# A change to a kernel

A Trainium2 kernel in Tile for eight cores. Each change is traced through the code before it is run; then its result is given, and at the end why.

## The inputs

From the reference program:

~~~python
D_MODEL = 4096
BATCH = 1
SEQ = 256
DEPTH = 1
CTX_LEN = 256
GRID_W = 64
MIX_WIDTH = D_MODEL
RET_WIDTH = MIX_WIDTH // 2
CONV_WIDTH = MIX_WIDTH - RET_WIDTH
RET_HEADS = 8
RET_HEAD_DIM = RET_WIDTH // RET_HEADS
RET_CHUNK = 128
CONV_KERNEL = 31
ROPE_BASE = 10000.0
NORM_EPS = 1e-6
IN_COLS = 4 * RET_WIDTH + 3 * CONV_WIDTH
kernel_name = "hymba_retention_conformer_dit_block"
_drawn_inputs = setup_float32
def setup_float32(seed: int = 0) -> dict:
    key = jax.random.key(0)
    ks = jax.random.split(key, 18)
    f32 = jnp.float32
    nrm = lambda k, s: jax.random.normal(k, s, f32)
    base_decay = jnp.log1p(-(2.0 ** (-5.0 - jnp.arange(RET_HEADS, dtype=f32))))
    return {
        "x": nrm(ks[0], (BATCH, SEQ, D_MODEL)),
        "c": nrm(ks[1], (BATCH, D_MODEL)),
        "ctx": nrm(ks[2], (BATCH, CTX_LEN, D_MODEL)),
        "c_ctx": nrm(ks[3], (D_MODEL,)),
        "ada_w": nrm(ks[4], (DEPTH, D_MODEL, 3 * D_MODEL)) * (0.5 * D_MODEL ** -0.5),
        "ada_b": 0.01 * nrm(ks[5], (DEPTH, 3 * D_MODEL)),
        "pre_norm_g": 1.0 + 0.05 * nrm(ks[6], (DEPTH, D_MODEL)),
        "post_norm_g": 1.0 + 0.05 * nrm(ks[7], (DEPTH, D_MODEL)),
        "w_in": nrm(ks[8], (DEPTH, D_MODEL, IN_COLS)) * (D_MODEL ** -0.5),
        "ret_log_decay_fwd": base_decay[None, :] * (1.0 + 0.1 * nrm(ks[9], (DEPTH, RET_HEADS))),
        "ret_log_decay_bwd": base_decay[None, :] * (1.0 + 0.1 * nrm(ks[10], (DEPTH, RET_HEADS))),
        "ret_gn_g": 1.0 + 0.05 * nrm(ks[11], (DEPTH, RET_WIDTH)),
        "conv_dw_w": nrm(ks[12], (DEPTH, CONV_KERNEL, CONV_WIDTH)) * (CONV_KERNEL ** -0.5),
        "conv_dw_b": 0.01 * nrm(ks[13], (DEPTH, CONV_WIDTH)),
        "conv_ln_g": 1.0 + 0.05 * nrm(ks[14], (DEPTH, CONV_WIDTH)),
        "conv_ln_b": 0.01 * nrm(ks[15], (DEPTH, CONV_WIDTH)),
        "w_out": nrm(ks[16], (DEPTH, MIX_WIDTH, D_MODEL)) * (MIX_WIDTH ** -0.5),
    }
def setup_float32(seed=0):
    import zlib
    import numpy as np
    out = dict(_drawn_inputs(seed))
    spreads = {}
    factors = {'ada_b': 4.012,
     'post_norm_g': 3.779,
     'ret_gn_g': 4.552,
     'conv_dw_b': 8.0,
     'conv_ln_g': 6.079,
     'conv_ln_b': 61.407}
    for name, (base, spread) in spreads.items():
        noise = np.random.default_rng([zlib.crc32(name.encode()), seed]).standard_normal(out[name].shape)
        drawn = base * np.exp(spread * noise) if base else spread * noise
        out[name] = __import__('jax').numpy.asarray(drawn.astype(out[name].dtype))
    for name, factor in factors.items():
        out[name] = (out[name] * factor).astype(out[name].dtype)
    return out
def setup_inputs():
    return {k: jnp.asarray(v).astype(jnp.bfloat16) for k, v in setup_float32(0).items()}
~~~

## The kernel

This version passes the check below.

~~~python
import math
import ml_dtypes
import numpy as np
from concourse import bass, mybir
from concourse.libnrt import PhysicalAddress, get_dma_mask_from_physical, logical_to_physical_core_id
F32 = mybir.dt.float32
BF16 = mybir.dt.bfloat16
Alu = mybir.AluOpType
Act = mybir.ActivationFunctionType
EPS = 1e-6
GROUPS = [list(range(8))]
S8 = ("core_a", "core_b", "hbm")
C_COS, C_SIN = 0, 512
C_N = 1024
C1_N = 136
C0_SELV, C0_SEL4, C0_SEL32 = 0, 2, 6
C0_N = 10
def input_shard_spec():
    return {
        "ret_log_decay_fwd": (None, S8),
        "ret_log_decay_bwd": (None, S8),
        "ret_gn_g": (None, S8),
        "conv_dw_w": (None, None, S8),
        "conv_dw_b": (None, S8),
        "conv_ln_g": (None, S8),
        "conv_ln_b": (None, S8),
        "c": (None, S8),
        "c_ctx": (S8,),
        "ada_w": (None, S8, None),
        "w_out": (None, None, S8),
        "post_norm_g": (None, S8),
    }
def _const_tables():
    z = np.zeros((128, C0_N), np.float32)
    z[0:32, C0_SELV] = 1.0
    z[32:64, C0_SELV + 1] = 1.0
    for R in range(8):
        for g in range(2):
            z[2 * R + g, C0_SEL4 + g] = 1.0
        for j in range(4):
            z[4 * R + j, C0_SEL32 + j] = 1.0 / 2048
    inv = (10000.0 ** (-np.arange(64, dtype=np.float32) / 64)).astype(np.float32)
    ang = inv[:, None] * np.concatenate([np.arange(4), np.arange(64)]).astype(np.float32)[None, :]
    cs, sn = np.cos(ang), np.sin(ang)
    t = np.concatenate([np.concatenate([cs, cs], 0), np.concatenate([sn, -sn], 0)], 1)
    return z.astype(ml_dtypes.bfloat16), t.astype(ml_dtypes.bfloat16)
def kernel(tc, ins, outs):
    from contextlib import ExitStack
    with ExitStack() as es:
        _body(tc, ins, outs, es)
def _body(tc, ins, outs, es):
    nc = tc.nc
    ve, ac, pe, gp, sy = nc.vector, nc.scalar, nc.tensor, nc.gpsimd, nc.sync
    out = outs[0]
    x = ins["x"][0].rearrange("(t p) (c r n) -> t p c r n", p=128, c=4, r=8)
    ctx = ins["ctx"][0].rearrange("(t p) (c r n) -> t p c r n", p=128, c=4, r=8)
    ada_w = ins["ada_w"][0].rearrange("(kt p) n -> p kt n", p=128)
    ada_b = ins["ada_b"][0]
    w_in = ins["w_in"][0].rearrange("(kt p) n -> p kt n", p=128)
    w_out = ins["w_out"][0].rearrange("(kt p) n -> p kt n", p=128)
    crow = ins["c"][0].rearrange("(r f) -> r f", f=128)
    ccrow = ins["c_ctx"].rearrange("(r f) -> r f", f=128)
    c0t, c1t = _const_tables()
    c0_d = nc.inline_tensor(c0t, name="consts_a")
    c1_d = nc.inline_tensor(c1t, name="consts_b")
    P = lambda name, bufs=1: es.enter_context(tc.tile_pool(name=name, bufs=bufs))
    pp = P("persist")
    blkp = P("blkp", 19)
    hp = P("hp", 4)
    ep = P("ep", 2)
    tmp = P("tmp", 2)
    latep = P("latep", 4)
    psA = es.enter_context(tc.psum_pool(name="psA", bufs=5))
    psB = es.enter_context(tc.psum_pool(name="psB", bufs=3))
    def T(shape, dt, name):
        return pp.tile(shape, dt, name=name)
    def L(shape, dt, name):
        return latep.tile(shape, dt, name=name, tag="l2k")
    def psb(shape, dt, name):
        return psB.tile(shape, dt, name=name, tag="psB")
    cst0 = T([128, C0_N], BF16, "cst0")
    v2 = T([8, 128], BF16, "v2")
    vb = T([12, 128], BF16, "vb")
    ac.dma_start(v2[0:4, :], crow)
    ac.dma_start(v2[4:8, :], ccrow)
    DEPTH = 4
    issued, gates = [], []
    def after(ld, ins):
        tc.add_manual_dep(ld.ins, ins.ins.name,
                          mybir.DependencyInfo(mybir.DependencyClass.Sync, mybir.DependencyReason.DATA))
    def bulk(ld):
        if len(issued) >= DEPTH:
            after(ld, issued[-DEPTH])
        for g in gates:
            after(ld, g[0])
            g[1] -= 1
        gates[:] = [g for g in gates if g[1]]
        issued.append(ld)
    def hold(i, n=DEPTH):
        gates.append([i, n])
    def blk_halves(view):
        t = blkp.tile([128, 2048], BF16, name="blk", tag="blk")
        a = view.shape[1]
        v = t[:].rearrange("p (a b) -> p a b", a=a)
        def load(i, eng=sy):
            s = slice(i * a // 2, (i + 1) * a // 2)
            ld = eng.dma_start(v[:, s], view[:, s])
            bulk(ld)
            return ld
        return v, load
    def blk(view):
        v, load = blk_halves(view)
        load(0)
        load(1)
        return v
    def ada_view(c, t, h):
        base = 4096 * t + 1024 * c + 512 * h
        return ada_w[:, :, base:base + 512]
    def load_ada(c, t, h):
        return blk(ada_view(c, t, h))
    def w_view(j, kb):
        return w_in[:, 8 * kb:8 * kb + 8, bass.ds(pid[0] * 256 + 2048 * j, 256)]
    def load_w(j, kb):
        W[j, kb] = blk(w_view(j, kb))
    W, ada, pid = {}, {}, []
    xs = T([128, 4, 512], BF16, "xs")
    def load_x(src, g0):
        for t in range(1 if g0 else 2):
            load_xt(src, g0, t)
    def load_xt(src, g0, t):
        return sy.dma_start(xs[:, g0 + t, :].rearrange("p (c r n) -> p c r n", c=4, r=1), src[t][:, :, bass.ds(pid[0], 1), :])
    def load_x1():
        after(load_xt(ctx, 2, 1), x_gate[0])
    x_gate = [None]
    ada[0] = {}
    ada[0][0, 0] = load_ada(0, 0, 0)
    ada[0][0, 1], load_a = blk_halves(ada_view(0, 0, 1))
    load_a(0, ac)
    ac.dma_start(cst0[:], c0_d[:, :])
    pid.append(sy.partition_id())
    load_x(x, 0)
    load_a(1)
    pgr = T([1, 512], BF16, "pgr")
    lgr = T([1, 2], BF16, "lgr")
    ada[0][1, 0] = load_ada(0, 1, 0)
    brow = ada_b.rearrange("(t c r f) -> t c r f", t=3, c=4, r=8)
    for t in range(2):
        sy.dma_start(vb[4 * t:4 + 4 * t, :].rearrange("c (r f) -> c r f", r=1), brow[t][:, bass.ds(pid[0], 1), :])
    sy.dma_start(vb[8:12, :].rearrange("c (r f) -> c r f", r=1),
                 ins["pre_norm_g"][0].rearrange("(c r f) -> c r f", c=4, r=8)[:, bass.ds(pid[0], 1), :])
    sy.dma_start(pgr[:], ins["post_norm_g"][:, :])
    ada[0][1, 1] = load_ada(0, 1, 1)
    sy.dma_start(lgr[:, 0:1], ins["ret_log_decay_fwd"][:, :])
    ORD0 = (4, 1, 2, 5, 6, 3, 0)
    ORD = (1, 2, 4, 5, 6, 3, 0)
    load_w(4, 0)
    sy.dma_start(lgr[:, 1:2], ins["ret_log_decay_bwd"][:, :])
    cst = T([128, C_N], BF16, "cst")
    cst1 = T([128, C1_N], BF16, "cst1")
    v3 = T([128, 256], BF16, "v3")
    pgs = T([128, 512], BF16, "pgs")
    Gg = T([128, 512], BF16, "Gg")
    D = T([128, 256], F32, "D")
    gp.iota(D[:], [[1, 256]], base=0, channel_multiplier=-1, allow_small_or_imprecise_dtypes=True)
    identb = T([128, 128], BF16, "identb")
    identF = T([128, 128], F32, "identF")
    ident, identf = identb[:], identF[:]
    selv = cst0[:, C0_SELV:C0_SELV + 2]
    cosT = cst[:, C_COS:C_COS + 512]
    sinT = cst[:, C_SIN:C_SIN + 512]
    H = [hp.tile([128, 8, 512], BF16, name="H", tag="h") for _ in range(4)]
    G = [T([128, 256], BF16, f"G{c}") for c in range(4)]
    sG2 = [T([128, 128], F32, f"sG2{v}") for v in range(2)]
    rowz = T([128, 131], BF16, "rowz")
    for t in sG2 + G:
        ve.memset(t[:], 0.0)
    cc_cm = tc.collective(replica_groups=GROUPS, sems=14,
                          shared_outs=[g[0:16, :] for g in sG2] + [g[0:64, :] for g in G] + [h[:] for h in H])
    cc = cc_cm.__enter__()
    s_h = [cc.sems[0:2], cc.sems[11:13], cc.sems[2:4], (cc.sems[4], cc.sems[13])]
    s_ss = cc.sems[5:7]
    s_a = cc.sems[7:11]
    ms = tc.manual_schedule(engines={mybir.EngineType.PE})
    ms.__enter__()
    ms2 = tc.manual_schedule(engines={mybir.EngineType.DVE, mybir.EngineType.Activation})
    ms2.__enter__()
    ve.tensor_single_scalar(ident, D[:, 0:128], 0.0, Alu.is_equal)
    ve.tensor_single_scalar(identf, D[:, 0:128], 0.0, Alu.is_equal)
    pv = psb([128, 8], BF16, "pv")
    pe.transpose(pv[:], v2[:], ident[0:8, 0:8])
    csM = T([128, 4, 32], BF16, "csM")
    ve.memset(csM[:], 0.0)
    ac.activation(csM[:, :, 0:2], pv[:].rearrange("p (v k) -> p k v", v=2), Act.Silu)
    bT = T([128, 12], F32, "bT")
    def bias_t():
        pvb = psb([128, 12], BF16, "pvb")
        x_gate[0] = pe.transpose(pvb[:], vb[:], ident[0:12, 0:12])
        ve.tensor_copy(bT[:], pvb[:])
        ve.tensor_scalar_add(bT[:, 4:8], bT[:, 4:8], 1.0)
    cf = T([128, C0_N], F32, "cf")
    ve.tensor_copy(cf[:], cst0[:])
    mhalf = T([128, 2], F32, "mhalf")
    ve.memset(mhalf[:], -0.5)
    epst = T([128, 1], F32, "epst")
    ve.memset(epst[:], EPS)
    onesw = T([128, 512], BF16, "onesw")
    ve.memset(onesw[:], 1.0)
    ones = onesw[:, 0:128]
    for t in (v3, Gg, rowz):
        ve.memset(t[:], 0.0)
    ve.memset(rowz[:, 3:4], 1.0)
    onesf = T([128, 128], F32, "onesf")
    ve.memset(onesf[:], 1.0)
    def stats(v):
        ss = tmp.tile([128, 2], F32, name="ss", tag="ss")
        for g in range(2):
            junk = tmp.tile([128, 512], BF16, name="junk", tag="qb")
            ac.activation(junk[:], xs[:, 2 * v + g, :], Act.Square, accum_out=ss[:, g:g + 1])
        pst2 = psb([2, 128], F32, "pst2")
        pe.matmul(pst2[:], lhsT=ss[:], rhs=identf, start=True, stop=True)
        sr2 = tmp.tile([2, 128], F32, name="sr2", tag="sr2")
        st = ac.copy(sr2[:], pst2[:])
        inc = cc.remote_dma_broadcast_einops(sG2[v][0:16, :], sr2[:], remote_sem=s_ss[v], repeat="R p f -> S (R p) f")
        cc.wait_inc(s_ss[v], inc, acquire=[sG2[v][0:16, :]])
        return st
    warm_ps = psA.tile([128, 512], F32, name="warm_ps", tag="psA")
    def pe_busy(n, wide=128):
        for _ in range(n):
            pe.matmul(warm_ps[:, 0:wide], lhsT=ones, rhs=onesw[:, 0:wide], start=True, stop=True)
    stats(0)
    warm = T([128, 1], F32, "warm")
    ac.activation(warm[:], epst[:], Act.Sqrt)
    last_e = [None]
    Es = {}
    def ada_mm(c, part=None):
        if not part:
            Es[c] = ep.tile([128, 8, 2, 128], BF16, name="E", tag="E")
        E = Es[c]
        for n, (t, h) in enumerate(((0, 0), (0, 1), (1, 0), (1, 1))):
            if part is not None and n // 2 != part:
                continue
            ps = psb([128, 4, 128], F32, "psada") if n < 2 or part else psA.tile([128, 4, 128], F32, name="psada", tag="psA")
            for k in range(4):
                pe.matmul(ps[32 * k:32 * k + 32, :, :], lhsT=csM[:, k, :], rhs=ada[c][t, h][:, k, :],
                          start=True, stop=True, tile_position=(0, 32 * k))
            if h == 0:
                ac.copy(E[:, 0:4, t, :], ps[:])
            else:
                last_e[0] = ve.tensor_copy(E[:, 4:8, t, :], ps[:])
        if part == 0:
            return
        inc = 0
        Ev = E[:].rearrange("p s t q -> p s (t q)")
        for v in range(2):
            inc += cc.remote_dma_broadcast_einops(G[c][32 * v:32 * v + 32, :], Ev[v::32], remote_sem=s_a[c],
                                                  rearrange="R j S f -> S (R j) f")
        cc.wait_inc(s_a[c], inc, acquire=[G[c][0:64, :]])
    xT = T([128, 4, 512], BF16, "xT")
    def x_norm(v):
        p4 = psb([128, 2], F32, "p4")
        pe.matmul(p4[:], lhsT=sG2[v][:], rhs=cf[:, C0_SEL4:C0_SEL4 + 2], start=True, stop=True)
        rs4 = tmp.tile([128, 2], F32, name="rs4", tag="rs4")
        ac.activation(rs4[:], p4[:], Act.Sqrt, bias=epst[:], scale=1.0 / 4096)
        ve.reciprocal(rs4[:], rs4[:])
        for g in range(2):
            ve.tensor_scalar_mul(xs[:, 2 * v + g, :], xs[:, 2 * v + g, :], rs4[:, g:g + 1])
    def x_transpose(v):
        ps = psb([128, 4, 256], BF16, "pstr")
        for c in range(4):
            for g in range(2):
                pe.transpose(ps[:, c, 128 * g:128 * g + 128], xs[:, 2 * v + g, 128 * c:128 * c + 128], ident)
        ve.tensor_copy(xT[:, 0, 256 * v:256 * v + 256], ps[:, 0, :])
        ac.copy(xT[:, 1:4, 256 * v:256 * v + 256], ps[:, 1:4, :])
    def fold(c):
        ps = psb([128, 2, 2], F32, "psfold")
        for t in range(2):
            pe.matmul(ps[:, t, :], lhsT=G[c][:, 128 * t:128 * t + 128], rhs=selv, start=True, stop=True)
        AS = T([128, 2, 2], F32, f"AS{c}")
        ve.tensor_scalar(AS[:, 1, :], ps[:, 1, :], bT[:, 4 + c:5 + c], bT[:, 8 + c:9 + c], Alu.add, Alu.mult)
        ve.tensor_scalar_add(AS[:, 0, :], ps[:, 0, :], bT[:, c:c + 1])
        hl = tmp.tile([128, 512], BF16, name="hl", tag="hl")
        def mod(v):
            s = slice(256 * v, 256 * v + 256)
            return ve.tensor_scalar(hl[:, s], xT[:, c, s], AS[:, 1, v:v + 1], AS[:, 0, v:v + 1], Alu.mult, Alu.add)
        def send(v):
            sm = s_h[c][v]
            s = slice(256 * v, 256 * v + 256)
            inc = cc.remote_dma_broadcast_einops(H[c][:, :, s], hl[:, s], remote_sem=sm, repeat="R p f -> S p R f")
            cc.wait_inc(sm, inc, acquire=[H[c][:, :, s]])
        if c:
            mod(0)
            send(0)
            mod(1)
            send(1)
        return mod, send
    acc = {g: T([128, 512], F32, f"acc{g}") for g in (0, 1, 2, 3, 4, 5, 6, "kc", "vc")}
    def proj(g, kb, mid=None):
        j = {"kc": 1, "vc": 2}.get(g, g)
        c0 = 256 if g in ("kc", "vc") else 0
        ps = psA.tile([128, 512], F32, name="psp", tag="psA")
        wt, ht = W[j, kb], H[kb]
        for h in range(2):
            if h and mid:
                mid()
            o = ps[:, 256 * h:256 * h + 256]
            for k in range(8):
                if j in (2, 3):
                    pe.matmul(o, lhsT=ht[:, k, c0 + 128 * h:c0 + 128 * h + 128], rhs=wt[:, k, :], start=k == 0, stop=k == 7)
                else:
                    pe.matmul(o, lhsT=wt[:, k, 128 * h:128 * h + 128], rhs=ht[:, k, c0:c0 + 256], start=k == 0, stop=k == 7)
        return ps
    GORD0 = (4, 1, 2, 5, "kc", "vc", 6, 3, 0)
    GORD = (1, 2, "kc", "vc", 4, 5, 6, 3, 0)
    W[ORD0[1], 0], load_a = blk_halves(w_view(ORD0[1], 0))
    load_x(ctx, 2)
    load_a(0)
    ada_mm(0, 0)
    x_norm(0)
    ada_mm(0, 1)
    bias_t()
    load_x1()
    x_transpose(0)
    pe_busy(7)
    hold(last_e[0], 1)
    load_a(1)
    mod, send = fold(0)
    hold(mod(0), 1)
    load_w(ORD0[2], 0)
    send(0)
    def tables_a():
        pv3 = psb([128, 2, 128], BF16, "pv3")
        for b in range(2):
            pe.transpose(pv3[:, b, :], v3[:, 128 * b:128 * (b + 1)], ident)
        ve.tensor_copy(v3T[:], pv3[:, :, 0:35])
        ve.memset(wch[:], 0.0)
        ve.tensor_scalar_mul(wch[:, :, 0:31], v3T[:, :, 0:31], 0.5)
    v3T = T([128, 2, 35], F32, "v3T")
    wch = T([128, 2, 32], BF16, "wch")
    lgf = T([128, 2], F32, "lgf")
    mask = T([128, 4, 256], F32, "mask")
    ln16 = T([128, 1], F32, "ln16")
    bfb = T([128, 2], F32, "bfb")
    nlgb = T([128, 1], F32, "nlgb")
    ve.memset(ln16[:], -math.log(16.0))
    D2 = T([128, 256], F32, "D2")
    gp.iota(D2[:], [[-1, 256]], base=0, channel_multiplier=1, allow_small_or_imprecise_dtypes=True)
    mt = lambda jt, n: xs[:, 2 * jt + n // 2, 256 * (n % 2):256 * (n % 2) + 256]
    def mask_dist(jt):
        ve.tensor_scalar(mt(jt, 0), D[:], -128.0 * jt, 0.0, Alu.add, Alu.max)
        ve.tensor_scalar(mt(jt, 1), D2[:], 128.0 * jt, 0.0, Alu.add, Alu.max)
        ve.tensor_scalar_add(mt(jt, 2), D[:], -128.0 * jt)
        ve.tensor_scalar(mt(jt, 3), D[:], 128.0 * jt, 1.0 / 16.0, Alu.not_equal, Alu.mult)
        if jt == 0:
            ve.tensor_scalar(bfb[:], lgf[:], 256.0, -math.log(16.0), Alu.mult, Alu.add)
            ve.tensor_scalar_mul(nlgb[:], lgf[:, 1:2], -1.0)
    me = {}
    def mask_exp(jt):
        ac.activation(mask[:, jt], mt(jt, 0), Act.Exp, bias=ln16[:], scale=lgf[:, 0:1])
        ac.activation(mask[:, 2 + jt], mt(jt, 2), Act.Exp, bias=bfb[:, 0:1], scale=lgf[:, 0:1])
        for n, (src, b, sc) in enumerate(((1, ln16[:], lgf[:, 1:2]), (2, bfb[:, 1:2], nlgb[:]))):
            me[jt, n] = tmp.tile([128, 256], F32, name="me", tag="t1k")
            ac.activation(me[jt, n][:], mt(jt, src), Act.Exp, bias=b, scale=sc)
    def mask_sum(jt):
        ve.tensor_tensor(mask[:, jt], mask[:, jt], me[jt, 0][:], Alu.add)
        ve.tensor_tensor(mask[:, jt], mask[:, jt], mt(jt, 3), Alu.subtract)
        ve.tensor_tensor(mask[:, 2 + jt], mask[:, 2 + jt], me[jt, 1][:], Alu.add)
    dg = T([128, 2, 32, 32], BF16, "dg")
    w4 = T([128, 2, 4, 8], BF16, "w4")
    id32 = T([128, 32], BF16, "id32")
    def spread_taps():
        for j in range(4):
            q = slice(32 * j, 32 * j + 32)
            gp.tensor_copy(id32[q, :], ident[q, q])
            for B in range(4):
                gp.tensor_copy(w4[q, :, B, :], wch[32 * B:32 * B + 32, :, j::4])
    small = []
    def load_small():
        if small:
            o, i = small.pop(0)
            after(sy.dma_start(o, i), issued[-DEPTH])
    def spread_tables():
        for n in range(2):
            for h, v in ((0, cst1[:, 68 * n:68 * n + 4].unsqueeze(2)), (1, cst1[:, 68 * n + 4:68 * n + 68].unsqueeze(1))):
                ac.copy(cst[:, 512 * n + 256 * h:512 * n + 256 * h + 256].rearrange("p (a b) -> p a b", a=4),
                               v.to_broadcast([128, 4, 64]))
    def build_dg(b, i):
        s = slice(16 * i, 16 * i + 16)
        ve.tensor_tensor(dg[:, b, s], w4[:, b].rearrange("p B m -> p (B m)")[:, s].unsqueeze(2).to_broadcast([128, 16, 32]),
                         id32[:].unsqueeze(1).to_broadcast([128, 16, 32]), Alu.mult)
    def store(g, kb, ps):
        if kb == 0:
            ac.copy(acc[g][:], ps[:])
        else:
            ve.tensor_tensor(acc[g][:], ps[:], acc[g][:], Alu.add)
    plg = psA.tile([128, 2], F32, name="plg", tag="psA")
    pe.matmul(plg[:], lhsT=ones[0:1, :], rhs=lgr[:], start=True, stop=True)
    ve.tensor_copy(lgf[:], plg[:])
    pgp = psA.tile([128, 512], F32, name="pgp", tag="psA")
    pe.matmul(pgp[:], lhsT=ones[0:1, :], rhs=pgr[:], start=True, stop=True)
    pe_busy(4, 512)
    hold(stats(1), 1)
    load_w(ORD0[3], 0)
    for kb in range(3):
        for i, g in enumerate(GORD if kb else GORD0):
            if i == 0:
                if kb == 0:
                    small += [(v3[0:31, :], ins["conv_dw_w"][0]),
                              (v3[31:32, :], ins["conv_dw_b"][:, :]),
                              (v3[32:33, :], ins["conv_ln_g"][:, :]),
                              (v3[33:34, :], ins["conv_ln_b"][:, :]),
                              (v3[34:35, :], ins["ret_gn_g"][:, :]),
                              (Gg[32:33, :], ada_b[bass.ds(pid[0] * 512 + 8192, 512)].unsqueeze(0)),
                              (cst1[:], c1_d[:, :])]
                ada[kb + 1] = {}
                for t, h in ((0, 0), (0, 1), (1, 0), (1, 1)):
                    ada[kb + 1][t, h] = load_ada(kb + 1, t, h)
                    load_small()
                for j in (ORD[2:] if kb else ORD0[4:]):
                    load_w(j, kb)
                    load_small()
                for j in (ORD[:2] if kb < 2 else (4, 5)):
                    load_w(j, kb + 1)
            store(g, kb, proj(g, kb, (lambda: x_norm(1)) if kb == 0 and i == 1 else None))
            if kb == 0 and i == 1:
                x_transpose(1)
                mod(1)
                send(1)
            if kb == 0 and i in (4, 5):
                ada_mm(1, i - 4)
            if kb and i == 3:
                ada_mm(kb + 1)
            if kb == 0 and i == 0:
                ac.copy(pgs[:], pgp[:])
            if i == (6 if kb == 0 else 5):
                fold(kb + 1)
            if kb == 0 and i == 7:
                tables_a()
            if kb == 0 and i > 6:
                mask_dist(i - 7)
            if kb == 1 and i == 0:
                mask_exp(0)
            if kb == 1 and i == 1:
                mask_sum(0)
            if kb == 1 and i == 4:
                mask_exp(1)
            if kb == 1 and i == 6:
                mask_sum(1)
            if kb == 1 and i == 0:
                spread_taps()
            if kb == 1 and i == 4:
                spread_tables()
            if kb == 1 and i > 6:
                build_dg(0, i - 7)
            if kb == 2 and i < 2:
                build_dg(1, i)
    ms2.__exit__(None, None, None)
    for j in (6, 3, 0, 1, 2):
        load_w(j, 3)
    wo = {}
    def load_wo(b):
        wo[b] = blk(w_out[:, 4 * b:4 * b + 4, :])
    cc_cm.__exit__(None, None, None)
    stG = T([128, 128], F32, "stG")
    ve.memset(stG[:], 0.0)
    Mc = hp.tile([128, 8, 512], BF16, name="Mc", tag="h")
    Mr = hp.tile([128, 8, 2, 256], BF16, name="Mr", tag="h")
    cc_cm = tc.collective(replica_groups=GROUPS, sems=6, shared_outs=[stG[0:32, :], Gg[0:32, :], Mc[:], Mr[:]])
    cc = cc_cm.__enter__()
    def fin(g, mid=None):
        return proj(g, 3, mid)
    psa = fin(4)
    ve.tensor_tensor(acc[4][:], psa[:], acc[4][:], Alu.add)
    psb_ = fin(5)
    ve.tensor_tensor(acc[5][:], psb_[:], acc[5][:], Alu.add)
    ac.activation(acc[5][:], acc[5][:], Act.Tanh, scale=0.5)
    up = T([128, 2, 288], BF16, "up")
    ve.memset(up[:, :, 0:16], 0.0)
    ve.memset(up[:, :, 270:288], 0.0)
    for b in (0, 1):
        s = slice(256 * b, 256 * b + 256)
        ve.scalar_tensor_tensor(up[:, b, 15:271], acc[5][:, s], 1.0, acc[4][:, s], Alu.add, Alu.mult)
    for b in range(4, 7):
        load_wo(b)
    wo[7], load_a = blk_halves(w_out[:, 28:32, :])
    load_a(0)
    gblk = {}
    def load_gate(b):
        gblk[b] = blk(ada_w[:, :, 8192 + 512 * b:8192 + 512 * b + 512])
    ms3 = tc.manual_schedule(engines={mybir.EngineType.DVE, mybir.EngineType.Activation, mybir.EngineType.Pool})
    ms3.__enter__()
    h2 = lambda t: t[:].rearrange("p (h t) -> p h t", h=2)
    half = lambda b: slice(256 * b, 256 * b + 256)
    u4 = T([128, 2, 4, 288], BF16, "u4")
    for n, (j, B) in enumerate((j, B) for j in range(4) for B in range(4)):
        o, i = u4[32 * j:32 * j + 32, :, B, 0:284], up[32 * B:32 * B + 32, :, j:j + 284]
        if n in (1, 6, 11):
            ac.copy(o, i)
        elif n in (3, 8, 13):
            gp.tensor_copy(o, i)
        else:
            ve.tensor_copy(o, i)
    yc = L([128, 2, 512], BF16, "yc")
    ps6 = fin(6)
    sgc = acc[6]
    ps3 = fin(3)
    sgr = acc[3]
    ve.tensor_tensor(sgc[:], ps6[:], sgc[:], Alu.add)
    for b in range(2):
        pc = psA.tile([128, 256], F32, name="pc", tag="psA")
        for m in range(8):
            for B in range(4):
                pe.matmul(pc[32 * B:32 * B + 32, :], lhsT=dg[:, b, 8 * B + m, :], rhs=u4[:, b, B, 4 * m:4 * m + 256],
                          start=m == 0, stop=m == 7, tile_position=(0, 32 * B))
        if b == 0:
            ve.tensor_tensor(sgr[:], ps3[:], sgr[:], Alu.add)
        ac.activation(yc[:, 0, half(b)], pc[:], Act.Identity, bias=v3T[:, b, 31:32])
        ve.tensor_tensor(yc[:, 1, half(b)], yc[:, 0, half(b)], yc[:, 0, half(b)], Alu.mult)
    st1 = T([4, 128], F32, "st1")
    def row_sums():
        pst = psb([128, 128], F32, "pst")
        for w in range(2):
            for tt in range(2):
                j = 2 * w + tt
                for b in range(2):
                    pe.matmul(pst[:], lhsT=rowz[:, 3 - j:131 - j], rhs=yc[:, w, 256 * b + 128 * tt:256 * b + 128 * tt + 128],
                              start=j + b == 0, stop=j + b == 4)
        hold(ac.copy(st1[:], pst[0:4, :]))
        inc = cc.remote_dma_broadcast_einops(stG[0:32, :], st1[:], remote_sem=cc.sems[0], repeat="R p f -> S (R p) f")
        cc.wait_inc(cc.sems[0], inc, acquire=[stG[0:32, :]])
    ps0 = fin(0, row_sums)
    load_a(1)
    for b in range(5):
        load_gate(b)
    gblk[5], load_a = blk_halves(ada_w[:, :, 8192 + 512 * 5:8192 + 512 * 6])
    load_a(0)
    ac.activation(sgc[:], sgc[:], Act.Silu)
    ac.activation(sgr[:], sgr[:], Act.Silu)
    kT = T([128, 2, 512], BF16, "kT")
    vv = T([128, 2, 512], BF16, "vv")
    qT = T([128, 2, 256], BF16, "qT")
    def rope_a(ps, a):
        qb = tmp.tile([128, 512], BF16, name="qb", tag="qr")
        ve.tensor_tensor(qb[:], ps[:], a[:], Alu.add)
        return qb
    def rope_cos(qb, tag="qb"):
        t1 = tmp.tile([128, 512], BF16, name="t1", tag=tag)
        ve.tensor_tensor(t1[:], qb[:], cosT, Alu.mult)
        return t1
    def rope_rot(qb, eng):
        t2 = tmp.tile([128, 512], BF16, name="t2", tag="qb" if eng is ve else "qr2")
        for o in (0, 64):
            eng.tensor_tensor(t2[o:o + 64, :], qb[64 - o:128 - o, :], sinT[64 - o:128 - o, :], Alu.mult)
            yield t2
    def rope_sin(qb, t1, dst):
        for t2 in rope_rot(qb, ve):
            pass
        ve.tensor_tensor(dst, h2(t1), h2(t2), Alu.add)
    Eg = [ep.tile([128, 8, 256], BF16, name="Eg", tag="E") for _ in range(2)]
    def gate_mm(b):
        psg = psA.tile([128, 512], F32, name="psg", tag="psA") if b in (1, 3, 7) else psb([128, 512], F32, "psg")
        for k in range(4):
            pe.matmul(psg[32 * k:32 * k + 32, :], lhsT=csM[:, k, :], rhs=gblk[b][:, k, :],
                      start=True, stop=True, tile_position=(0, 32 * k))
        for i in range(2):
            (ve.tensor_copy if b > 3 and b % 2 else ac.copy)(Eg[i][:, b, :], psg[:, 256 * i:256 * i + 256])
    qq = rope_a(ps0, acc[0])
    t1q = rope_cos(qq)
    def meanvar(p, name, gap=None):
        mv = T([128, 2, 2], F32, name + "mv")
        var = T([128, 2], F32, name + "var")
        ve.tensor_copy(mv[:], p[:])
        ve.tensor_tensor(var[:], mv[:, 0, :], mv[:, 0, :], Alu.mult)
        ve.tensor_tensor(var[:], mv[:, 1, :], var[:], Alu.subtract)
        ve.tensor_scalar(var[:], var[:], 0.0, EPS, Alu.max, Alu.add)
        gp.tensor_tensor(mv[:, 1, :], var[:], mhalf[:], Alu.pow)
        res = gap() if gap else None
        ve.tensor_tensor(mv[:, 0, :], mv[:, 0, :], mv[:, 1, :], Alu.mult)
        dia = L([128, 2, 2, 2, 128], BF16, name + "dia")
        mvb = T([128, 2, 2], BF16, name + "mvb")
        ve.tensor_copy(mvb[:], mv[:])
        mvl = T([128, 2, 2], F32, name + "mvl")
        ve.tensor_tensor(mvl[:], mv[:], mvb[:], Alu.subtract)
        rep = psb([128, 2, 256], F32, name + "rep")
        mv_gn[0] = mv, mvl
        return dia, rep, res
    mv_gn = [None]
    def replicate(dia, rep, mv, tt):
        for e in range(2):
            for w in range(2):
                ve.tensor_scalar_mul(dia[:, tt, e, w, :], ident, mv[e][:, 1 - w, tt:tt + 1])
            pe.matmul(rep[:, :, 128 * tt:128 * tt + 128], lhsT=ones, rhs=dia[:, tt, e], start=e == 0, stop=e == 1)
    pstc = psb([128, 2, 2], F32, "pstc")
    def token_stats():
        pe.matmul(pstc[:].rearrange("p w t -> p (w t)"), lhsT=stG[:], rhs=cf[:, C0_SEL32:C0_SEL32 + 4], start=True, stop=True)
    ps1 = fin(1, token_stats)
    dia, rep, _ = meanvar(pstc, "ln", lambda: rope_sin(qq, t1q, qT[:]))
    qk = rope_a(ps1, acc[1])
    rot_k = rope_rot(qk, gp)
    next(rot_k)
    def ln_rows():
        for tt in range(2):
            replicate(dia, rep, mv_gn[0], tt)
    pskc = fin("kc")
    psv = fin(2, ln_rows)
    t1k = rope_cos(qk, "qr2")
    t2k = next(rot_k)
    gp.tensor_tensor(kT[:, :, 0:256], h2(t1k), h2(t2k), Alu.add)
    z = h2(acc[4])
    mixc = T([128, 512], BF16, "mixc")
    for b in range(2):
        ve.tensor_tensor(z[:, b], yc[:, 0, half(b)], rep[:, 0, :], Alu.mult)
    for b in range(2):
        ve.tensor_tensor(z[:, b], z[:, b], rep[:, 1, :], Alu.subtract)
        last = ac.activation(z[:, b], z[:, b], Act.Silu, bias=v3T[:, b, 33:34], scale=v3T[:, b, 32:33])
    ac.activation(warm[:], epst[:], Act.Sqrt)
    ve.tensor_tensor(kT[:, :, 256:512], h2(pskc), h2(acc["kc"]), Alu.add)
    for b in range(2):
        ve.tensor_tensor(mixc[:, half(b)], z[:, b], sgc[:, half(b)], Alu.mult)
        sm = cc.sems[(1, 5)[b]]
        inc = cc.remote_dma_broadcast_einops(Mc[:, :, half(b)], mixc[:, half(b)], remote_sem=sm, repeat="R p f -> S p R f")
        cc.wait_inc(sm, inc, acquire=[Mc[:, :, half(b)]])
    hold(last)
    load_a(1)
    load_gate(6)
    load_wo(0)
    load_gate(7)
    for b in range(1, 4):
        load_wo(b)
    xr = {}
    def load_x(tt, h):
        return blk(ins["x"][0, 128 * tt:128 * tt + 128, 2048 * h:2048 * h + 2048].rearrange("p (a b) -> p a b", a=4))
    xr[0] = [load_x(0, h) for h in range(2)]
    ve.tensor_tensor(vv[:, 0], psv[:], acc[2][:], Alu.add)
    psvc = fin("vc")
    PT = L([128, 4, 256], BF16, "PT")
    ve.tensor_tensor(vv[:, 1], psvc[:], acc["vc"][:], Alu.add)
    for jh in (1, 0):
        ps = psA.tile([128, 512], F32, name="pss", tag="psA")
        for j2 in range(2):
            jt = 2 * jh + j2
            for h in range(2):
                pe.matmul(ps[:, 256 * j2:256 * j2 + 256], lhsT=kT[:, h, 128 * jt:128 * jt + 128], rhs=qT[:, h, :],
                          start=h == 0, stop=h == 1)
        ve.tensor_tensor(PT[:, 2 * jh:2 * jh + 2, :], ps[:].rearrange("p (j t) -> p j t", j=2), mask[:, 2 * jh:2 * jh + 2, :], Alu.mult)
    for b in range(4):
        gate_mm(b)
    ms3.__exit__(None, None, None)
    pr = psA.tile([128, 2, 256], F32, name="pret", tag="psA")
    for tt in range(2):
        for jt in range(4):
            pe.matmul(pr[:, tt, :], lhsT=PT[:, jt, 128 * tt:128 * tt + 128], rhs=vv[:, jt // 2, 256 * (jt % 2):256 * (jt % 2) + 256],
                      start=jt == 0, stop=jt == 3)
    st6 = T([128, 2, 6], F32, "st6")
    mvr = T([128, 2, 2], F32, "mvr")
    rsr = T([128, 2], F32, "rsr")
    u = L([128, 2, 256], F32, "u")
    mx = T([128, 2, 256], BF16, "mx")
    for tt in range(2):
        ve.bn_stats(st6[:, tt, :], pr[:, tt, :])
    for tt in range(2):
        ve.bn_aggr(mvr[:, tt, :], st6[:, tt, :])
    ac.activation(rsr[:], mvr[:, :, 1], Act.Sqrt, bias=epst[:])
    for tt in range(2):
        ve.scalar_tensor_tensor(u[:, tt, :], pr[:, tt, :], mvr[:, tt, 0:1], sgr[:, 256 * tt:256 * tt + 256], Alu.subtract, Alu.mult)
    ve.reciprocal(rsr[:], rsr[:])
    for tt in range(2):
        ve.tensor_scalar_mul(mx[:, tt, :], u[:, tt, :], rsr[:, tt:tt + 1])
    halves = (slice(0, 256), slice(256, 512))
    py = [[psA.tile([128, 256], F32, name="py", tag="psA") for _ in range(2)] for _ in range(2)]
    def oproj(half, tt, rs=range(8), order=None, cols=(0, 1)):
        for R, b in order or [(R, b) for R in rs for b in range(2)]:
            w = wo[(4 if half == 0 else 0) + R // 2]
            m = Mc[:, R, 256 * b + 128 * tt:256 * b + 128 * tt + 128] if half == 0 else Mr[:, R, tt, 128 * b:128 * b + 128]
            for n in cols:
                i = pe.matmul(py[tt][n][:], lhsT=m, rhs=w[:, 2 * (R % 2) + b, halves[n]],
                          start=half == 0 and R + b == 0, stop=half == 1 and R == 7 and b == 1)
        return i
    mixr = T([128, 2, 2, 128], BF16, "mixr")
    def ret_out(tt):
        pT = psb([128, 2, 128], BF16, "pT")
        for b in range(2):
            pe.transpose(pT[:, b, :], mx[:, tt, 128 * b:128 * b + 128], ident)
        ve.tensor_scalar_mul(mixr[:, tt, 0, :], pT[:, 0, :], v3T[:, 0, 34:35])
        ac.activation(mixr[:, tt, 1, :], pT[:, 1, :], Act.Identity, scale=v3T[:, 1, 34:35])
        sm = cc.sems[2 if tt == 0 else 4]
        inc = cc.remote_dma_broadcast_einops(Mr[:, :, tt, :], mixr[:, tt].rearrange("p b t -> p (b t)"), remote_sem=sm, repeat="R p f -> S p R f")
        cc.wait_inc(sm, inc, acquire=[Mr[:, :, tt, :]])
    oproj(0, 0, order=[(R, 0) for R in range(8)] + [(R, 1) for R in range(2)])
    ret_out(0)
    ret_out(1)
    F = [hp.tile([128, 8, 512], BF16, name="F", tag="h") for _ in range(2)]
    for f in F:
        gp.memset(f[:], 0.0)
    oproj(0, 0, order=[(R, 1) for R in range(2, 8)])
    oproj(0, 1)
    oproj(1, 0, range(2))
    for b in range(4, 8):
        gate_mm(b)
    oproj(1, 1, range(1))
    inc = 0
    for i in range(2):
        inc += cc.remote_dma_broadcast_einops(Gg[0:32, 256 * i:256 * i + 256], Eg[i][0::32], remote_sem=cc.sems[3],
                                              rearrange="R j S f -> S (R j) f")
    cc.wait_inc(cc.sems[3], inc, acquire=[Gg[0:32, :]])
    cc_cm.__exit__(None, None, None)
    sG = [T([8, 128], F32, f"sG{tt}") for tt in range(2)]
    cc_cm = tc.collective(replica_groups=GROUPS, sems=4, shared_outs=[f[:] for f in F] + [s[:] for s in sG])
    cc = cc_cm.__enter__()
    gpr = acc["kc"]
    on8c = T([8, 1], F32, "on8c")
    ve.memset(on8c[:], 1.0)
    ssy, rr = {}, {}
    yb = [T([128, 512], BF16, f"yb{tt}") for tt in range(2)]
    def row_stats(tt, n):
        p = py[tt][n]
        s = halves[n]
        sq = tmp.tile([128, 512], BF16, name="sq", tag="qb")
        ssy.setdefault(tt, []).append(T([128, 1], F32, f"ssy{tt}_{n}"))
        ac.activation(sq[:, s], p[:], Act.Square, accum_out=ssy[tt][-1][:])
        ve.tensor_tensor(yb[tt][:, s], p[:], gpr[:, s], Alu.mult)
    def row_send(tt):
        pt = psb([1, 128], F32, "pt")
        for n, t in enumerate(ssy[tt]):
            pe.matmul(pt[:], lhsT=t[:], rhs=identf, start=n == 0, stop=n == len(ssy[tt]) - 1)
        sr = T([1, 128], F32, f"sr{tt}")
        cp = ac.copy(sr[:], pt[:])
        inc = cc.remote_dma_broadcast_einops(sG[tt][:], sr[:], remote_sem=cc.sems[2 * tt], repeat="R p f -> S (R p) f")
        cc.wait_inc(cc.sems[2 * tt], inc, acquire=[sG[tt][:]])
        return cp
    def row_rs(tt):
        pt2 = psb([128, 1], F32, "pt2")
        pe.matmul(pt2[:], lhsT=sG[tt][:], rhs=on8c[:], start=True, stop=True)
        rr[tt] = T([128, 1], F32, f"rr{tt}")
        ac.activation(rr[tt][:], pt2[:], Act.Sqrt, bias=epst[:], scale=1.0 / 4096)
        ve.reciprocal(rr[tt][:], rr[tt][:])
    def send_home(tt):
        sm = cc.sems[2 * tt + 1]
        for arm in tc.SwitchCoreId([mybir.EngineType.Pool], n=512):
            me = arm.logical % 8
            phys = [logical_to_physical_core_id(arm.logical - me + r, arm.node_id_4, trn_type="TRN2") for r in range(8)]
            masks = [get_dma_mask_from_physical(p, phys[0]) for p in phys]
            home = PhysicalAddress.from_phys(phys[0])
            if me == 0:
                gp.tensor_copy(F[tt][:, 0, :], yb[tt][:])
                cc.wait_inc(sm, sum(bin(m).count("1") for m in masks[1:]), acquire=[F[tt][:]])
            else:
                cc.remote_dma(F[tt][:, me, :], yb[tt][:], remote_sem=sm, pid=home.pnc, routing_id=home.rid, dma_engine_mask=masks[me])
    def out_dve(tt, rs):
        for R in rs:
            ve.scalar_tensor_tensor(F[tt][:, R, :], F[tt][:, R, :], rr[tt][:], xr[tt][R // 4][:, R % 4, :], Alu.mult, Alu.add)
    dg = {}
    def diag(tt):
        dg[tt] = [T([128, 128], BF16, f"dg{tt}_{i}") for i in range(2)]
        ve.tensor_scalar_mul(dg[tt][0][:], ident, rr[tt][:])
        ve.scalar_tensor_tensor(dg[tt][1][:], ident, rr[tt][:], dg[tt][0][:], Alu.mult, Alu.subtract)
    def out_pe(tt, rs):
        for R in rs:
            ps = psb([128, 512], F32, "po")
            pe.matmul(ps[:], lhsT=ident, rhs=xr[tt][R // 4][:, R % 4, :], start=True, stop=False)
            for i in range(2):
                pe.matmul(ps[:], lhsT=dg[tt][i][:], rhs=F[tt][:, R, :], start=False, stop=i == 1)
            ac.copy(F[tt][:, R, :], ps[:])
    def store_out(tt, parts):
        with tc.If(pid[0] == 0):
            for a, b in parts:
                sy.dma_start(out[0, 128 * tt:128 * tt + 128, 512 * a:512 * b].rearrange("p (r f) -> p r f", f=512), F[tt][:, a:b, :])
    last = [(R, b) for R in range(8) for b in range(2)]
    oproj(1, 0, range(2, 4))
    oproj(1, 1, range(1, 2))
    oproj(1, 0, range(4, 6))
    psg2 = psb([128, 512], F32, "psg2")
    pe.matmul(psg2[:], lhsT=ones, rhs=Gg[:], start=True, stop=True)
    ve.tensor_tensor(gpr[:], psg2[:], pgs[:], Alu.mult)
    for n in range(2):
        oproj(1, 0, order=last[12:], cols=(n,))
        row_stats(0, n)
    oproj(1, 1, order=last[4:6])
    send_home(0)
    sr0 = row_send(0)
    gate1 = oproj(1, 1, order=last[6:11])
    row_rs(0)
    out_dve(0, (0,))
    gates.append([gate1, 2])
    xr[1] = [load_x(1, 0)]
    for n in range(2):
        oproj(1, 1, order=last[11:], cols=(n,))
        row_stats(1, n)
    send_home(1)
    sr1 = row_send(1)
    gates.append([sr1, 2])
    xr[1].append(load_x(1, 1))
    diag(0)
    out_pe(0, (4, 5, 6))
    out_dve(0, (1, 2, 3, 7))
    store_out(0, ((0, 2), (4, 6), (2, 4), (6, 8)))
    row_rs(1)
    diag(1)
    out_pe(1, (4, 5, 6, 7))
    out_dve(1, range(4))
    store_out(1, ((0, 1), (4, 5), (1, 2), (5, 6), (2, 4), (6, 8)))
    cc_cm.__exit__(None, None, None)
    ms.__exit__(None, None, None)
~~~

## The check

Each version is built for the chip and then run in the instruction-level simulator with its race detector on. The run must end, and the outputs must be finite and agree with the reference within bounds. A version can fail by a data race, a semaphore race, a deadlock, NaN or inf, wrong values, a read of memory that it has not written, or a refusal by the build. The simulator fills memory that was never written with NaN and refuses most reads of bytes that still belong to an earlier tile. Tile gives a tile its slot at its first write; tiles of one tag take their slots in the order in which the code first writes them, while other ready work may be reordered; a deadlock over slots is found when the kernel is built.

## Change 1, to the kernel above

~~~diff
--- before.py
+++ after.py
@@ -688,7 +688,7 @@
     oproj(0, 0, order=[(R, 0) for R in range(8)] + [(R, 1) for R in range(2)])
     ret_out(0)
     ret_out(1)
-    F = [hp.tile([128, 8, 512], BF16, name="F", tag="h") for _ in range(2)]
+    F = [hp.tile([128, 8, 258], F32, name="F", tag="h") for _ in range(2)]
     for f in F:
         gp.memset(f[:], 0.0)
     oproj(0, 0, order=[(R, 1) for R in range(2, 8)])
@@ -703,51 +703,40 @@
                                               rearrange="R j S f -> S (R j) f")
     cc.wait_inc(cc.sems[3], inc, acquire=[Gg[0:32, :]])
     cc_cm.__exit__(None, None, None)
-    sG = [T([8, 128], F32, f"sG{tt}") for tt in range(2)]
-    cc_cm = tc.collective(replica_groups=GROUPS, sems=4, shared_outs=[f[:] for f in F] + [s[:] for s in sG])
+    cc_cm = tc.collective(replica_groups=GROUPS, sems=2, shared_outs=[f[:] for f in F])
     cc = cc_cm.__enter__()
     gpr = acc["kc"]
-    on8c = T([8, 1], F32, "on8c")
-    ve.memset(on8c[:], 1.0)
-    ssy, rr = {}, {}
-    yb = [T([128, 512], BF16, f"yb{tt}") for tt in range(2)]
+    rr = {}
+    yb = [T([128, 258], F32, f"yb{tt}") for tt in range(2)]
     def row_stats(tt, n):
         p = py[tt][n]
         s = halves[n]
         sq = tmp.tile([128, 512], BF16, name="sq", tag="qb")
-        ssy.setdefault(tt, []).append(T([128, 1], F32, f"ssy{tt}_{n}"))
-        ac.activation(sq[:, s], p[:], Act.Square, accum_out=ssy[tt][-1][:])
-        ve.tensor_tensor(yb[tt][:, s], p[:], gpr[:, s], Alu.mult)
-    def row_send(tt):
-        pt = psb([1, 128], F32, "pt")
-        for n, t in enumerate(ssy[tt]):
-            pe.matmul(pt[:], lhsT=t[:], rhs=identf, start=n == 0, stop=n == len(ssy[tt]) - 1)
-        sr = T([1, 128], F32, f"sr{tt}")
-        cp = ac.copy(sr[:], pt[:])
-        inc = cc.remote_dma_broadcast_einops(sG[tt][:], sr[:], remote_sem=cc.sems[2 * tt], repeat="R p f -> S (R p) f")
-        cc.wait_inc(cc.sems[2 * tt], inc, acquire=[sG[tt][:]])
-        return cp
+        ac.activation(sq[:, s], p[:], Act.Square, accum_out=yb[tt][:, 256 + n:257 + n])
+        return ve.tensor_tensor(yb[tt][:, 0:256].bitcast(BF16)[:, s], p[:], gpr[:, s], Alu.mult)
     def row_rs(tt):
-        pt2 = psb([128, 1], F32, "pt2")
-        pe.matmul(pt2[:], lhsT=sG[tt][:], rhs=on8c[:], start=True, stop=True)
         rr[tt] = T([128, 1], F32, f"rr{tt}")
-        ac.activation(rr[tt][:], pt2[:], Act.Sqrt, bias=epst[:], scale=1.0 / 4096)
+        junk = T([128, 8, 2], F32, f"ssj{tt}")
+        ac.activation(junk[:], F[tt][:, :, 256:258], Act.Identity, accum_out=rr[tt][:])
+        ac.activation(rr[tt][:], rr[tt][:], Act.Sqrt, bias=epst[:], scale=1.0 / 4096)
         ve.reciprocal(rr[tt][:], rr[tt][:])
     def send_home(tt):
-        sm = cc.sems[2 * tt + 1]
+        sm = cc.sems[tt]
         for arm in tc.SwitchCoreId([mybir.EngineType.Pool], n=512):
             me = arm.logical % 8
             phys = [logical_to_physical_core_id(arm.logical - me + r, arm.node_id_4, trn_type="TRN2") for r in range(8)]
             masks = [get_dma_mask_from_physical(p, phys[0]) for p in phys]
             home = PhysicalAddress.from_phys(phys[0])
             if me == 0:
+                if tt == 0:
+                    cc.wait_entry_barrier(synchronizes=[F[0][:], F[1][:]])
                 gp.tensor_copy(F[tt][:, 0, :], yb[tt][:])
                 cc.wait_inc(sm, sum(bin(m).count("1") for m in masks[1:]), acquire=[F[tt][:]])
             else:
                 cc.remote_dma(F[tt][:, me, :], yb[tt][:], remote_sem=sm, pid=home.pnc, routing_id=home.rid, dma_engine_mask=masks[me])
     def out_dve(tt, rs):
         for R in rs:
-            ve.scalar_tensor_tensor(F[tt][:, R, :], F[tt][:, R, :], rr[tt][:], xr[tt][R // 4][:, R % 4, :], Alu.mult, Alu.add)
+            ve.scalar_tensor_tensor(F[tt][:, R, 0:256].bitcast(BF16), F[tt][:, R, 0:256].bitcast(BF16), rr[tt][:], xr[tt][R // 4][:, R % 4, :], Alu.mult, Alu.add)
     dg = {}
     def diag(tt):
         dg[tt] = [T([128, 128], BF16, f"dg{tt}_{i}") for i in range(2)]
@@ -758,12 +747,12 @@
             ps = psb([128, 512], F32, "po")
             pe.matmul(ps[:], lhsT=ident, rhs=xr[tt][R // 4][:, R % 4, :], start=True, stop=False)
             for i in range(2):
-                pe.matmul(ps[:], lhsT=dg[tt][i][:], rhs=F[tt][:, R, :], start=False, stop=i == 1)
-            ac.copy(F[tt][:, R, :], ps[:])
+                pe.matmul(ps[:], lhsT=dg[tt][i][:], rhs=F[tt][:, R, 0:256].bitcast(BF16), start=False, stop=i == 1)
+            ac.copy(F[tt][:, R, 0:256].bitcast(BF16), ps[:])
     def store_out(tt, parts):
         with tc.If(pid[0] == 0):
             for a, b in parts:
-                sy.dma_start(out[0, 128 * tt:128 * tt + 128, 512 * a:512 * b].rearrange("p (r f) -> p r f", f=512), F[tt][:, a:b, :])
+                sy.dma_start(out[0, 128 * tt:128 * tt + 128, 512 * a:512 * b].rearrange("p (r f) -> p r f", f=512), F[tt][:, a:b, 0:256].bitcast(BF16))
     last = [(R, b) for R in range(8) for b in range(2)]
     oproj(1, 0, range(2, 4))
     oproj(1, 1, range(1, 2))
@@ -774,24 +763,23 @@
     for n in range(2):
         oproj(1, 0, order=last[12:], cols=(n,))
         row_stats(0, n)
-    oproj(1, 1, order=last[4:6])
     send_home(0)
-    sr0 = row_send(0)
-    gate1 = oproj(1, 1, order=last[6:11])
-    row_rs(0)
-    out_dve(0, (0,))
+    gate1 = oproj(1, 1, order=last[4:9])
     gates.append([gate1, 2])
     xr[1] = [load_x(1, 0)]
-    for n in range(2):
-        oproj(1, 1, order=last[11:], cols=(n,))
-        row_stats(1, n)
+    oproj(1, 1, order=last[9:11])
+    oproj(1, 1, order=last[11:], cols=(0,))
+    row_stats(1, 0)
+    oproj(1, 1, order=last[11:], cols=(1,))
+    row_rs(0)
+    sent = row_stats(1, 1)
     send_home(1)
-    sr1 = row_send(1)
-    gates.append([sr1, 2])
+    gates.append([sent, 2])
     xr[1].append(load_x(1, 1))
+    out_dve(0, (0, 1))
     diag(0)
-    out_pe(0, (4, 5, 6))
-    out_dve(0, (1, 2, 3, 7))
+    out_pe(0, (4, 5, 6, 7))
+    out_dve(0, (2, 3))
     store_out(0, ((0, 2), (4, 6), (2, 4), (6, 8)))
     row_rs(1)
     diag(1)
~~~

### Trace

1. The diff, hunk by hunk.
- `F`: two tiles under tag `h` go from [128,8,512] BF16 to [128,8,258] F32. The `gp.memset` lines are unchanged.
- The last collective goes from 4 semaphores to 2 and no longer shares `sG`. `sG`, `on8c`, `ssy`, `sr` and `row_send` go away.
- `yb` becomes [128,258] F32. `row_stats` puts the sum of squares in column `256 + n` and the BF16 data in columns 0:256 through a bitcast.
- `row_rs` sums `F[tt][:, :, 256:258]` on ScalarE instead of using a matmul.
- `send_home` uses `cc.sems[tt]`, and core 0 gains `cc.wait_entry_barrier(...)` when `tt == 0`.
- `out_dve`, `out_pe` and `store_out` use bitcast slices of `F`.
- The tail changes matmul order, gates and the split of rows between `out_dve` and `out_pe`.

2. Space. A tile under `h` was 8*512*2 = 8192 bytes per partition and becomes 8*258*4 = 8256. With four slots that adds 256 bytes. Each `yb` goes from 1024 to 1032 bytes and each `ssj` adds 64, so even with padding the growth is under 0.5 KiB. Removed are two `sG` of 512, two `sr` of 512 and small tiles, more than 2 KiB. The total falls, so there is no refusal for space.

3. Slots of `h`. `H` holds four, `Mc` and `Mr` take the first two released, and `F` the next two. Their first writes are still the two `gp.memset` calls, in the same place. The memset covers all 258 columns, so columns 256:258 are also defined on every core.

4. Are all bytes of `yb[tt]` written before the send? Trip n=0: ScalarE writes column 256, and VectorE writes BF16 elements 0:256, which are F32 columns 0:128. Trip n=1: column 257 and BF16 elements 256:512, columns 128:256. Together that is 0:258, and each pair of `row_stats` calls precedes its `send_home`. The engines write disjoint bytes. Tile supplies the semaphores from both to the Pool reader.

5. Operand legality. `p[:]` is the only PSUM input of the VectorE instruction; `gpr` is in SBUF. A 256-column F32 slice seen as BF16 has 512 elements; the row step of `F` becomes 516 elements and every start is at a multiple of 4 bytes. The last dimension stays contiguous for the store DMA, and 512 matches `f=512` and the `xr` slice. Matmul `rhs` is BF16 [128,512] against a BF16 `lhsT`, within one bank. The accumulator outputs are F32, so no low-precision accumulation arises.

6. Does the F32 copy on GpSimd damage packed BF16 pairs? `gp.tensor_copy(F[tt][:, 0, :], yb[tt][:])` is F32 to F32. Each word's exponent comes from the upper BF16 value, which is finite, so no word looks like NaN or inf. A subnormal word needs an upper element that is zero or subnormal, which data of ordinary size hardly gives, and its harm would be one tiny element. The remote DMA has F32 on both sides and so no cast.

7. Semaphores. `sems=2` and `sm = cc.sems[tt]` give index 0 and 1, one semaphore per tile. Core 0 waits for the sum of popcounts of `masks[1:]`; the seven senders each use `masks[me]`. The count is unchanged, and no other increment uses either semaphore because `row_send` is gone.

8. What did the removed `row_send` provide? It was the only send of core 0 in this collective, and it made every core hear from every other. Now core 0 only receives. The added `cc.wait_entry_barrier(synchronizes=[F[0][:], F[1][:]])` stands in the arm of core 0, once, before the first access. The other arms still open with `cc.remote_dma` into `F[0]`, a target listed in `shared_outs`. How the builder attaches the barrier to a first remote DMA is not printed; the call does not alter those lines. Could the barrier block? Core 0's readiness hangs on its memsets and on entering the collective, neither of which needs a peer's `send_home`. No cycle is visible.

9. `row_rs` on each core. On core 0, `cc.wait_inc(..., acquire=[F[tt][:]])` names the whole tile, so ScalarE's read of columns 256:258 follows all eight contributions. It sums 8*2 = 16 partial sums, each over 256 columns, giving 4096 columns; `scale=1.0 / 4096` fits. On cores 1 to 7 the columns hold memset zeros, giving sqrt(1e-6) and a finite reciprocal. Those cores do not store, since `tc.If(pid[0] == 0)` guards the DMA.

10. Does `rr[tt]` read stale data? The accumulator output is written by one ScalarE instruction and read by the next, then by VectorE. Tile tracks these as dependencies through the named tile, including the in-place Sqrt. Identity is filler in every table set per the Trainium skill's ScalarE page, so no missing function.

11. Matmul coverage for tt=1. R=0 by `range(1)`, R=1 by `range(1, 2)`, then `last[4:9]`, `last[9:11]`, and `last[11:]` for column 0 and column 1. Indices 4 to 15 each occur once per column; `stop` falls at R=7, b=1. For tt=0 the ranges 0-1, 2-3, 4-5 and `last[12:]` are untouched. Each `py` has its own psA tile, so no open group shares a bank.

12. Does the moved `row_rs(0)` before `row_stats(1, 1)` create a cycle? On core 0 it waits for the peers' `send_home(0)`, which needs their `row_stats(0, ...)` and not core 0's `row_rs(0)`. On peers it reads local memset data. `sent` may be delayed but not circularly. PE order is manual and has no instruction there any more; `diag(0)` and `out_pe(0, ...)` come after the last `oproj`.

13. Slots of `blk`. Counting from `wo[4]` as 0: four `wo`, six gates, gate 6, `wo[0]`, gate 7, three `wo`, two `xr[0]` make 18. So `xr[1][0]` is number 18 and replaces the tile before `wo[4]`, a finished `W[2, 3]`; `xr[1][1]` can take the slot of `gblk[0]`, last read in `gate_mm(0)`. Both are free before `gate1` and `sent`. Each gate has count 2, and each `load_x` issues two loads, so the gates are used up.

14. Output rows. tt=0: `out_dve` 0, 1, then 2, 3; `out_pe` 4 to 7. tt=1: `out_pe` 4 to 7, `out_dve` 0 to 3. All eight are written once before their store. In-place writes touch 0:256 only and leave the statistics columns alone.

15. Weighing. Coverage, counts, slots and values close. The riskiest access is a peer's write into `F[0][:, me, :]` against core 0's memset; it is likely closed by the `shared_outs` entry and the entry barrier attached to the peer's own first remote DMA, whose internals are not printed. The forecast is a pass, with a residual chance of a race or refusal around that barrier.

Verdict before the run: it passes the check (chance of passing: 74 in 100).

### Result

The version passed the check.

## Why change 1 passed

A near version produced NaN or inf:

~~~text
concourse.bass_interp.WorkerFailure: Worker process crashed during simulation: 2 (exit code 1), 3 (exit code 1), 4 (exit code 1), 6 (exit code 1), 8 (exit code 1)
Worker 2 raised bass_rust.NonfiniteError: yb1_1744 has 2 nan elements, 0.0030281007751937986%
(The other workers' errors are in this exception's `raised`, and on stderr.)
~~~

From that version to this one (the hunks that bear on the fault; 2 others are left out):

~~~diff
--- before.py
+++ after.py
@@ -689,5 +689,5 @@
     ret_out(0)
     ret_out(1)
-    F = [hp.tile([128, 8, 516], BF16, name="F", tag="h") for _ in range(2)]
+    F = [hp.tile([128, 8, 258], F32, name="F", tag="h") for _ in range(2)]
     for f in F:
         gp.memset(f[:], 0.0)
@@ -708,15 +708,15 @@
     gpr = acc["kc"]
     rr = {}
-    yb = [T([128, 516], BF16, f"yb{tt}") for tt in range(2)]
+    yb = [T([128, 258], F32, f"yb{tt}") for tt in range(2)]
     def row_stats(tt, n):
         p = py[tt][n]
         s = halves[n]
         sq = tmp.tile([128, 512], BF16, name="sq", tag="qb")
-        ac.activation(sq[:, s], p[:], Act.Square, accum_out=yb[tt][:, 512 + 2 * n:514 + 2 * n].bitcast(F32))
-        return ve.tensor_tensor(yb[tt][:, s], p[:], gpr[:, s], Alu.mult)
+        ac.activation(sq[:, s], p[:], Act.Square, accum_out=yb[tt][:, 256 + n:257 + n])
+        return ve.tensor_tensor(yb[tt][:, 0:256].bitcast(BF16)[:, s], p[:], gpr[:, s], Alu.mult)
     def row_rs(tt):
         rr[tt] = T([128, 1], F32, f"rr{tt}")
         junk = T([128, 8, 2], F32, f"ssj{tt}")
-        ac.activation(junk[:], F[tt][:, :, 512:516].bitcast(F32), Act.Identity, accum_out=rr[tt][:])
+        ac.activation(junk[:], F[tt][:, :, 256:258], Act.Identity, accum_out=rr[tt][:])
         ac.activation(rr[tt][:], rr[tt][:], Act.Sqrt, bias=epst[:], scale=1.0 / 4096)
         ve.reciprocal(rr[tt][:], rr[tt][:])
@@ -731,6 +731,5 @@
                 if tt == 0:
                     cc.wait_entry_barrier(synchronizes=[F[0][:], F[1][:]])
-                gp.tensor_copy(F[tt][:, 0, 512:516].bitcast(F32), yb[tt][:, 512:516].bitcast(F32))
-                gp.tensor_copy(F[tt][:, 0, 0:512], yb[tt][:, 0:512])
+                gp.tensor_copy(F[tt][:, 0, :], yb[tt][:])
                 cc.wait_inc(sm, sum(bin(m).count("1") for m in masks[1:]), acquire=[F[tt][:]])
             else:
~~~

The place that could most easily have broken is `yb[tt]`, one tile holding BF16 products and F32 sums of squares. The line that keeps it right is `yb = [T([128, 258], F32, f"yb{tt}") for tt in range(2)]`, with `F` declared F32 to match.

The near version declared `yb` as [128, 516] BF16 and wrote the sums into columns 512:516 through `.bitcast(F32)`. Read as BF16, each sum's low half is 16 mantissa bits that can spell a NaN. The message, `yb1_1744 has 2 nan elements, 0.0030281007751937986%`, fits: 2 of 128*516 = 66048. There are 256 low halves, and about one in 256 random patterns is a NaN.

Core 0 in that version copied the sums through an F32 bitcast, so the whole-tile BF16 read in `cc.remote_dma(F[tt][:, me, :], yb[tt][:], ...)` is the likely trigger; the message names no instruction.

Declared F32, a sum is one finite word. Two packed products also form a finite word, because its exponent lies in the upper, finite BF16 value.

The deciding rule, from the message and inferred, is that elements are tested in the dtype they are accessed as. A copy without a cast should only move those bytes on a chip; not run.

The trace in hindsight. The forecast was right. Step 6 decided it: "Each word's exponent comes from the upper BF16 value, which is finite" is the property that this layout needs. The step applied it only to core 0's copy, not to the peers' whole-tile send, and the last step ranked the barrier as riskiest instead. Found false: in step 6, "its harm would be one tiny element". A word whose upper element is zero or subnormal also carries the lower element, which can be of ordinary size, so flushing that word would lose both; the result does not turn on it. Recounted and agreeing: 256 bytes over four `h` slots, 16 sums of 256 columns, number 18 for `xr[1][0]`, matmul indices 0 to 15. Step 8, and its reuse in step 15, rested on a barrier whose workings are not printed; the pass settles in the simulator that it neither raced nor blocked.

To carry over. When a change packs F32 statistics beside BF16 data in one tile that is sent whole, check which dtype the tile is declared and read as: the low half of an F32 word can be a BF16 NaN, while finite BF16 pairs read as F32 stay finite.
